# A change to a kernel

A Trainium2 kernel in raw Bass. Each change is traced through the code before it is run; then its result is given, and at the end why.

## The inputs

From the reference program:

~~~python
D_MODEL = 1024
BATCH = 1
SEQ = 256
DEPTH = 2
GRID_W = 64
N_MEM = 256
EPS = 1e-6
POOL_WIDTH = D_MODEL // 2
POOL_GROUPS = 4
POOL_GROUP_W = POOL_WIDTH // POOL_GROUPS
POOL_WINDOWS = (2, 4, 8, 16)
MLA_HEADS = 8
MLA_NOPE = 64
MLA_ROPE = 32
MLA_V = 64
MLA_QK = MLA_NOPE + MLA_ROPE
Q_LORA = D_MODEL // 4
KV_LORA = D_MODEL // 8
ROPE_THETA = 10000.0
Q_BLOCK = 128
W_IN_EVEN = POOL_WIDTH + Q_LORA + KV_LORA + MLA_ROPE
MIX_EVEN = POOL_WIDTH + MLA_HEADS * MLA_V
NA_HEADS = 16
NA_HEAD_DIM = 64
NA_KH = 8
NA_KW = 16
NA_WIDTH = NA_HEADS * NA_HEAD_DIM
MEM_HEADS = 4
MEM_HEAD_DIM = D_MODEL // MEM_HEADS
D_FF = 4 * D_MODEL
N_A = DEPTH // 2
N_B = DEPTH - N_A
D_FF_2 = 2816
D_RNN = 1280
N_GATE_BLOCKS = 5
GATE_BW = D_RNN // N_GATE_BLOCKS
CONV_WIDTH = 4
LRU_C = 8.0
N_HEADS = 16
HEAD_DIM = D_MODEL // N_HEADS
DILATION_PAIRS = ((128, 1), (512, 4), (2048, 16))
N_GROUPS = len(DILATION_PAIRS)
DEEPNORM_ALPHA = float((2 * DEPTH) ** 0.25)
LN_EPS = 1e-5
NEG_INF = -1e30
def setup_inputs(seed=0):
    out = dict(first_inputs(seed))
    for name, value in second_inputs(seed + 1).items():
        if name != "x":
            out[name + "_2"] = value
    return out
def setup_inputs(seed=0):
    import zlib
    import numpy as np
    out = dict(_drawn_inputs(seed))
    spreads = {}
    factors = {'mix_norm_g': 3.968,
     'xattn_norm_g': 8.0,
     'mem_q_g': 8.0,
     'mem_tok_norm_g': 8.0,
     'mem_k_g': 8.0,
     'pool_scale': 4.604,
     'q_lora_g': 8.0,
     'kv_lora_g': 8.0,
     'mla_q_g': 8.0,
     'mla_k_g': 8.0,
     'na_q_g': 8.0,
     'na_k_g': 8.0,
     'na_rpb': 5.233,
     'rg_conv_b_2': 5.529,
     'rg_gate_b_2': 45.699}
    for name, (base, spread) in spreads.items():
        noise = np.random.default_rng([zlib.crc32(name.encode()), seed]).standard_normal(out[name].shape)
        drawn = base * np.exp(spread * noise) if base else spread * noise
        out[name] = __import__('jax').numpy.asarray(drawn.astype(out[name].dtype))
    for name, factor in factors.items():
        out[name] = (out[name] * factor).astype(out[name].dtype)
    return out
~~~

## The kernel

This version passes the check below. Parts that the changes do not touch are left out, as marked.

~~~python
from contextlib import ExitStack
import numpy as np
import concourse.bass as bass
from concourse import mybir
F32 = mybir.dt.float32
F32R = mybir.dt.float32r
ALU = mybir.AluOpType
ACT = mybir.ActivationFunctionType
AX = mybir.AxisListType
P = 128
S = 256
D = 1024
DC = D // P
D_FF = 4096
MEM_HEADS = 4
MLA_HEADS, MLA_NOPE, MLA_ROPE, MLA_QK, MLA_V = 8, 64, 32, 96, 64
NA_HEADS = 16
GRID_W, GRID_H = 64, S // 64
NA_KH, NA_KW = 8, 16
# ... lines 20 to 23 left out
RC = 1280 // P
DILATIONS = (1, 4, 16)
REACH = 128
HEADS = 16
ALPHA = float(4 ** 0.25)
FIRST_MEAN = 4
DVE_RECENTRE = 3
GELU_A, GELU_B = float(np.sqrt(2 / np.pi) * 0.044715), 1 / 0.044715
NEG = -1e30
# ... lines 33 to 38 stand in the diff
    if _l == 1:
        STREAM += [("na_q", 8, 1024, 8), ("na_k", 8, 1024, 8), ("na_v", 8, 1024, 4), ("out_o", 8, 1024, 8)]
    STREAM += [(f"mq{_l}", 8, 1024, 8), (f"mo{_l}", 8, 1024, 8)]
# ... lines 42 to 52 left out
def starts(table, col=1):
    at, out = 0, {}
# ... lines 55 to 63 left out
ACC0 = starts(STREAM, 3)
# ... lines 65 to 75 left out
VEC0 = starts([("mla", 16), ("mq0", 8), ("na", 16), ("mq1", 8)])
ONCE = {"mla": 1, "mq0": 2, "na": 3, "mq1": 4}
PAIR0 = starts([("mla", 4), ("na", 4)])
HEAD0 = starts([("mla", 8), ("mem0", 4), ("na", 16), ("mem1", 4), ("dil", 16)])
# ... lines 80 to 85 stand in the diff
    ("mq1", 2), ("mk", 2), ("cq", 2), ("ckv", 1), ("ps", 4), ("mlaq", 1), ("mlak", 1), ("naq", 1),
    ("nak", 1), ("lng", 48), ("lnb", 48), ("cw", 40), ("cb", 10), ("gb", 20), ("lam", 10), ("poolw", 512)])
NPARAM = sum(n for _, n in PARAMS)
CCOL = starts(CONSTS := [("ident", 128), ("ones", 128), ("pick2", 30), ("pick1", 15), ("rot", 96), ("namask", 64),
                         ("cos", 256), ("sin", 256)])
NCONST = sum(n for _, n in CONSTS)
class Pos:
    def __init__(self, base, i=0, per=0):
        self.base, self.i, self.per = base, i, per
# ... lines 95 to 104 left out
def turns(eng, n, size, first=0, last=0):
    assert n % size == 0
    g = n // size
    first, last = min(first, g), min(last, max(g - first, 0))
# ... lines 109 to 119 left out
def build(nc, dram, out):
    ctx = ExitStack()
    with ctx:
        def sb(name, shape, dt=F32):
            return ctx.enter_context(nc.sbuf_tensor(name, shape, dt))
        def sem(name):
            return ctx.enter_context(nc.semaphore(name))
# ... lines 127 to 131 left out
        spare = sb("spare", [P, DC, S])
# ... lines 133 to 135 left out
        act_hi, act_lo = act_both[:, :, 0, :], act_both[:, :, 1, :]
        big = sb("big", [P, 40, S])
        scr = sb("scr", [P, 2304])
        par = sb("par", [P, NPARAM])
        con = sb("con", [P, NCONST])
        tiny = sb("tiny", [P, 126])
        pt = ctx.enter_context(nc.psum_tensor("pt", [P, 8, 512], F32))
        def chunks(t, k, n):
            return t[:, k:k + n, :].rearrange("p k s -> p (k s)")
        ident = con[:, CCOL["ident"]:CCOL["ident"] + P]
        ones = con[:, CCOL["ones"]:CCOL["ones"] + P]
        def pick(name, c):
            if name == "na":
# ... lines 149 to 155 stand in the diff
        pool_a = chunks(spare, 0, 8).rearrange("p (s g t) -> p s g t", s=2, g=4)
        heads_wide = chunks(spare, 0, 4)[0:HEADS]
        dist = chunks(spare, 0, 8)[:, 0:3 * TRI].rearrange("p (g k) -> p g k", g=3)
        root = scr[:, 1536:1792]
        rstd = scr[:, 1792:2048]
# ... lines 161 to 167 left out
        mean_sum = scr[:, 2048:2304]
        hroot = [scr[:, 0:512], scr[:, 512:1024]]
        act_a = [scr[:, 0:256], scr[:, 256:512]]
# ... lines 171 to 178 stand in the diff
        rsum = [tiny[:, 10:12], tiny[:, 12:14]]
        q_rstd = tiny[:, 84:116].rearrange("p (t h) -> p t h", t=2)
        ln_rest, ln_restsq, ln_var, ln_rs = (tiny[:, c:c + 2] for c in (50, 52, 54, 56))
        warm = tiny[:, 58:59]
        ln_shift = scr[:, 512:768]
        ln_rest_wide = scr[:, 0:S]
        decay, minus_decay = tiny[:, 20:30], tiny[:, 116:126]
        halfb = tiny[:, 30:50]
# ... lines 187 to 192 stand in the diff
            return chunks(y, 2 * p, 2) if 2 * p < DC else chunks(spare, 0, 2)
        def gain(name, k=0, n=1, rows=P):
            return par[0:rows, PCOL[name] + k:PCOL[name] + k + n]
# ... lines 196 to 201 left out
        bias_landed = [sem("bias_landed0"), sem("bias_landed1")]
# ... lines 203 to 208 left out
        acc_free = sem("acc_free")
# ... lines 210 to 226 left out
        vec_sum = sem("vec_sum")
        vec_root = sem("vec_root")
        vec_rstd = sem("vec_rstd")
        spread = sem("spread")
        vec_normed = sem("vec_normed")
        heads_wide_ready = sem("heads_wide_ready")
        q_gained = sem("q_gained")
        k_padded = sem("k_padded")
        rotary_tables = sem("rotary_tables")
        turned = sem("turned")
        rot_cos = sem("rot_cos")
# ... lines 238 to 243 stand in the diff
        group_sum = sem("group_sum")
        probs_ready = sem("probs_ready")
        probs_turned = sem("probs_turned")
# ... lines 247 to 289 left out
        def _(sp):
            few = PCOL["poolw"]
            sp.dma_start(par[:, 0:few], dram["params"][:, 0:few]).then_inc(loaded, 16)
            for n in range(2):
                sp.dma_start(chunks(spare, 4 * n, 4), dram["mem"][:, 4 * n * S:4 * n * S + 4 * S]
                             ).then_inc(mem_landed[n], 16)
                if n == 0:
                    sp.dma_start(raw[:, 0, 0:WIDTH[0]], dram["mem_k"][0, :, :]).then_inc(raw_landed[0], 16)
            for name, n, width, _ in STREAM:
                size = 4 if n % 4 == 0 else n
                for k, i in turns(sp, n, size, first=1):
                    for j in range(size):
# ... lines 302 to 304 left out
                        if u.base >= RING:
                            sp.wait_ge(lo_split, u(1 - RING))
                        if name == "rg":
                            kind, nth = RG_ORDER[k + j]
                            source = dram["rg_" + kind][nth, :, :]
# ... lines 310 to 315 stand in the diff
                            sp.dma_start(par[:, few:], dram["params"][:, few:]).then_inc(more_loaded, 16)
                            sp.dma_start(chunks(x, 0, 8), dram["x"]).then_inc(more_loaded, 16)
            for m in range(DC):
                sp.wait_ge(ln_out, 5 * DC + m + 1)
                sp.dma_start(out[:, m, :], x[:, m, :]).then_inc(stored, 16)
            sp.wait_ge(stored, 16 * DC)
        @block_.tensor
        def _(pe):
# ... lines 324 to 389 left out
            def project_tokens(name, within=None):
                u0, halves = UNIT0[name], CHUNKS[name] // 2
                for n in range(halves):
                    pe.wait_ge(acc_free, ACC0[name] + 2 * n - 2)
                    for q in range(4):
                        u = u0 + 4 * n + q
                        pe.wait_ge(lo_split, u + 1)
                        for kk in range(2):
                            k = 2 * q + kk
                            w = slice(kk * 512, kk * 512 + 512)
                            for t in range(2):
                                ts = slice(t * P, t * P + P)
                                o = pt[:, 2 * n + t, :]
                                nc.tensor.matmul(o, in_hi[:, k, ts], w_hi[:, u % RING, w],
                                                 start=(k == 0), stop=False)
                                nc.tensor.matmul(o, in_lo[:, k, ts], w_hi[:, u % RING, w],
                                                 start=False, stop=False)
                                mm = nc.tensor.matmul(o, in_hi[:, k, ts], w_lo[:, u % RING, w],
                                                      start=False, stop=(k == DC - 1))
                        mm.then_inc(unit_used, 1)
                        if within:
                            within(4 * n + q)
# ... lines 412 to 423 left out
            def vec_sum_of(name, c):
                rows = MLA_QK if name == "mla" else P
                pe.wait_ge(vec_sq, VEC0[name] + c + 1)
                sq = y[0:rows, c % 8, :]
                if c < 8:
                    h, heads = {"na": (2 * c, con[:, CCOL["pick2"] + 14:CCOL["pick2"] + 16]),
                                "mla": (c, ones[0:rows, 0:1])}.get(name, (c // 2, ones[:, 0:1]))
                    n = 2 if name == "na" else 1
                    if name not in ("na", "mla") and c % 2 == 0:
                        return
                    parts = [sq] if name in ("na", "mla") else [y[:, c - 1, :], sq]
                    for t in range(2):
                        for k, part in enumerate(parts):
                            mm = nc.tensor.matmul(pt[:, 7, HEADS * t + h:HEADS * t + h + n],
                                                  part[:, t * P:t * P + P], heads,
                                                  start=(k == 0), stop=(k == len(parts) - 1))
                    mm.then_inc(vec_sum, len(parts))
                else:
                    n = HEADS if name == "na" else MLA_HEADS
                    mm = nc.tensor.matmul(pt[0:n, 6, 0:S], pick(name, c - 8), sq, start=(c == 8), stop=(c == 15))
                    mm.then_inc(vec_sum, 1)
# ... lines 445 to 452 left out
            def spread_pair(name, i, bank):
                n, rows = (HEADS, P) if name == "na" else (MLA_HEADS, MLA_QK)
                for c in range(2):
                    at = 2 * i + c
                    if name == "na":
                        heads = heads_wide[:, at * P:at * P + P]
                    else:
                        heads = ident[0:n, at:at + 1].broadcast_to([n, rows])
                    mm = nc.tensor.matmul(pt[0:rows, bank, c * S:c * S + S], heads, all_rstd[0:n],
                                          start=True, stop=True)
                mm.then_inc(spread, 1)
# ... lines 464 to 471 left out
            def attend(name, heads, score, turn, value, first=None):
                h0 = HEAD0[name]
                for s in range(heads + 3):
# ... lines 475 to 482 stand in the diff
                    if 2 <= s < heads + 2:
                        h = s - 2
                        pe.wait_ge(probs_ready, h0 + h + 1)
# ... lines 486 to 494 left out
            def scores_of(q, k, parts, banks=4):
                def go(h):
                    for t in range(2):
                        for n in range(parts):
                            mm = nc.tensor.matmul(pt[:, h % banks, t * S:t * S + S], q(h, n)[:, t * P:t * P + P],
                                                  k(h, n), start=(n == 0), stop=(n == parts - 1))
                    return mm
                return go
            def turn_full(h):
                pr = probs(h).rearrange("p (t k) -> p t k", t=2)
# ... lines 505 to 509 left out
            def value_64(v, width):
                def go(h):
                    r = 64 * (h % 2)
                    for kt in range(2):
                        at = kt * width + h * 64
                        mm = nc.tensor.matmul(pt[r:r + 64, 7, 0:S], v[:, at:at + 64],
                                              probs_t(h)[:, kt * S:kt * S + S],
                                              start=(kt == 0), stop=(kt == 1))
                    return mm
                return go
# ... lines 520 to 567 left out
            for t in range(2):
                ts = slice(t * P, t * P + P)
# ... lines 570 to 592 left out
            def mla_spread(s):
                if s % 2 == 0 and s < 6:
                    if s == 4:
                        pe.wait_ge(vec_normed, PAIR0["mla"] + 2)
                    if s == 2:
                        pe.wait_ge(vec_normed, PAIR0["mla"] + 1)
# ... lines 599 to 602 left out
            def memory_attention(l):
# ... lines 604 to 607 left out
                def value(h):
                    for n in range(2):
                        for kt in range(2):
                            at = kt * 1024 + h * 256 + n * P
# ... lines 612 to 619 left out
                def score(h):
                    pe.wait_ge(acc_free, ACC0[f"mq{l}"] + 5 + h)
# ... lines 622 to 632 left out
            memory_attention(0)
            mlp(0)
            project("na_q", 8, ins, from_in("mix1"), after=lambda: stats("mix1"),
# ... lines 636 to 657 stand in the diff
            def column_sums(bank, src, start):
                for t in range(2):
                    mm = nc.tensor.matmul(pt[:, bank + t, 0:1], src[:, t * P:t * P + P], ones[:, 0:1],
# ... lines 661 to 667 left out
            def into_layer_norm(name, kc, wait_src, n, first_k=0):
# ... lines 669 to 680 left out
                column_sums(4, spare[:, DC - 1, :], False).then_inc(var_ready, 1)
# ... lines 682 to 743 left out
            def dil_turn(h):
                pr = probs(h)
# ... lines 746 to 758 left out
        def _(act):
# ... lines 760 to 772 left out
            def units(name, upm=1, before=None, after=None, hold=False):
                n = UNITS[name]
                size = 4 * upm if n % 4 == 0 else n
                for k, i in turns(act, n, size, last=1):
                    for j in range(size):
                        if before:
                            act.wait_ge(unit_used, Pos(UNIT0[name] + k + j, i, size)(1))
                            before(Pos(k + j, i, size))
                        if not (hold and k + j == n - 1):
                            split(Pos(UNIT0[name] + k + j + RING, i, size))
                        if after and j % upm == upm - 1:
                            after(Pos((k + j) // upm, i, size // upm))
# ... lines 785 to 790 left out
            def next_input(name):
                def go(m):
                    k = m.base
                    act.wait_ge(acc_free, ACC0[PRODUCER[name]] + k + 1)
                    nc.scalar.activation(in_hi[:, k, :], x[:, k, :], ACT.Copy,
                                         scale=1.0 if name == "b2" else gain(name, k)).then_inc(in_hi_ready, 1)
                return go
            def rms_root(name):
                n = RMS.index(name)
                act.wait_ge(stat_ready, n + 1)
                nc.scalar.activation(root, pt[:, 4, 0:S], ACT.Sqrt, bias=eps, scale=1.0 / D).then_inc(root_ready, 1)
# ... lines 802 to 806 left out
            def mem_k_norms(m):
                g = m.base
                if g < MEM_HEADS:
                    act.wait_ge(acc_free, ACC0["mem_k"] + 2 * g + 2)
# ... lines 811 to 814 left out
                if 1 <= g <= MEM_HEADS:
# ... lines 816 to 818 left out
                    nc.scalar.activation(hroot[(g - 1) % 2][:, 0:S], pt[:, 6 + (g - 1) % 2, 0:S], ACT.Sqrt,
                                         bias=eps, scale=1.0 / 256).then_inc(hroot_ready, 1)
            def vec_square(name, c, at):
                v0, rows = VEC0[name], MLA_QK if name == "mla" else P
                if c >= 8:
                    act.wait_ge(vec_sum, v0 + c - 7)
                nc.scalar.activation(y[0:rows, c % 8, :], big[0:rows, at + c, :], ACT.Square).then_inc(vec_sq, 1)
            def vec_roots(name, width, rows=0):
                act.wait_ge(vec_sum, VEC0[name] + (16 if rows else 8))
                if rows:
                    nc.scalar.activation(all_rstd[0:rows], pt[0:rows, 6, 0:S], ACT.Sqrt, bias=eps[0:rows],
                                         scale=1.0 / width)
                h = MEM_HEADS if rows == 0 else rows
# ... lines 832 to 845 stand in the diff
                    if s >= 4:
                        h = s - 4
                        act.wait_ge(heads_out, h0 + h + 1)
# ... lines 849 to 857 left out
            def exps_plain(h):
                for t in range(2):
                    e = nc.scalar.activation(probs(h)[:, t * S:t * S + S], pt[:, h % 4, t * S:t * S + S], ACT.Exp,
                                             scale=q_rstd[:, t, h:h + 1], bias=nmax[h % 2][:, t:t + 1], accum_out=esum[h % 2][:, t:t + 1])
# ... lines 862 to 869 stand in the diff
                v = sums[h % 2].rearrange("p (g k) -> p g k", g=3)
                for t, r in ((0, slice(0, P)), (1, slice(P, TRI))):
                    e = nc.scalar.activation(v[:, :, r], v[:, :, r], ACT.Exp, bias=nmax[h % 2][:, t:t + 1],
# ... lines 873 to 876 left out
            nc.scalar.activation(sp_t, sp_s, ACT.Exp, scale=-1.0).then_inc(step0, 1)
# ... lines 878 to 885 left out
            act.dma_start(chunks(spare, 0, 8), dram["pool_a"]).then_inc(pool_a_landed, 16)
# ... lines 887 to 891 left out
            act.wait_ge(acc_free, ACC0["in_t"] + 3)
            nc.scalar.activation(chunks(big, 8, 3), chunks(big, 4, 3), ACT.Square).then_inc(hsq_ready, 1)
# ... lines 894 to 913 left out
            for c in range(MLA_HEADS):
                act.wait_ge(acc_free, ACC0["uq"] + c + 1)
                vec_square("mla", c, 4)
                if c == 1:
                    act.wait_ge(mixed, 2)
                    for g in range(4):
                        nc.scalar.activation(act_hi[:, g, :], pt[:, 6 + g // 2, (g % 2) * S:(g % 2) * S + S],
                                             ACT.Copy, scale=gain("ps", g)).then_inc(act_hi_ready, 1)
# ... lines 922 to 934 left out
            act.wait_ge(acc_free, ACC0["out_e"])
# ... lines 936 to 938 left out
            vec_roots("mla", MLA_QK, MLA_HEADS)
            for u in range(3):
                split(Pos(UNIT0["uq"] + RING + u))
# ... lines 942 to 947 stand in the diff
                return pt[:, 7 - 2 * (h % 2), :].rearrange("p (n s) -> p n s", n=2), act_hi[:, 2 * h:2 * h + 2, :], act_lo[:, 2 * h:2 * h + 2, :]
            attend("mla", MLA_HEADS, exps_plain, 512, out_64("mla"))
            units("out_e", after=next_input("xa0"))
            def queries_after(name, norm, gained=False):
                def go(m):
                    root_at(norm)(m)
                    for c in range(3) if m.base == 3 else [m.base - 1] if m.base > 3 else []:
                        act.wait_ge(acc_free, ACC0[name] + c + 1)
                        vec_square("na" if name == "na_q" else name, c, 0)
                        if gained:
                            act.wait_ge(vec_sq, VEC0[name] + c + 1)
# ... lines 959 to 1009 left out
            def keys_after(m):
                c = m.base + DC - 1
                act.wait_ge(acc_free, ACC0["na_q"] + c + 1)
                vec_square("na", c, 0)
            def values_after(m):
                if m.base == 0:
                    keys_after(Pos(DC))
                if m.base == 2:
                    vec_roots("na", 64, HEADS)
# ... lines 1019 to 1036 stand in the diff
            def ln_squares(n):
                def square(k):
                    nc.scalar.activation(spare[:, k, :], y[:, k, :], ACT.Square).then_inc(lnsq_ready, 1)
                def after(m):
# ... lines 1041 to 1050 left out
            def layer_norm(n, held, last=False):
                act.wait_ge(var_done, n + 1)
                nc.scalar.activation(ln_rs, ln_var, ACT.Sqrt, bias=lneps).then_inc(ln_root, 1)
# ... lines 1054 to 1068 left out
            def swiglu(l, f, n):
# ... lines 1070 to 1072 left out
                def half(m):
                    p = Pos(m.base // 2, m.i, m.per // 2)
                    if m.base % 2 == 1:
                        act.wait_ge(act_ready, p.shift(a0)(-1))
                    nc.scalar.activation((act_c if m.base % 2 else act_b)[p.base % 2], pt[:, m.base % 4, S:2 * S],
                                         ACT.Copy).then_inc(half_copied, 1)
# ... lines 1079 to 1090 left out
            def gates(n):
                if n:
                    act.wait_ge(gate_exp, 2 * n)
                for q in range(2):
                    nc.scalar.activation(act_a[q], pt[:, 4 + q, 0:S], ACT.Tanh, scale=0.5,
                                         bias=halfb[:, 2 * n + q:2 * n + q + 1]).then_inc(gate_tanh, 1)
                for q in range(2):
# ... lines 1098 to 1100 left out
                    nc.scalar.activation(act_b[q], pt[:, 6 + q, 0:S], ACT.Tanh, scale=0.5,
                                         bias=halfb[:, RC + c:RC + c + 1]).then_inc(gate_tanh, 1)
            def decays(n):
                act.wait_ge(gate_tanh, 4 * n + 2)
                for q in range(2):
                    c = 2 * n + q
                    nc.scalar.activation(big[:, 20 + c, :], act_a[q], ACT.Tanh, scale=decay[:, c:c + 1],
                                         bias=decay[:, c:c + 1])
                    nc.scalar.activation(lru_a(n)[:, q * S:q * S + S], act_a[q], ACT.Exp, scale=minus_decay[:, c:c + 1],
                                         bias=minus_decay[:, c:c + 1]).then_inc(gate_exp, 1)
# ... lines 1111 to 1165 left out
        def _(dve):
# ... lines 1167 to 1179 left out
            def units(name, upm=1, before=None, after=None, hold=False):
                n, u0 = UNITS[name], UNIT0[name]
                size = 4 * upm if n % 4 == 0 else n
                for k, i in turns(dve, n, size, last=1):
                    for j in range(size):
                        m = Pos((k + j) // upm, i, size // upm)
                        ends = j % upm == upm - 1
                        if before and ends:
                            dve.wait_ge(unit_used, Pos(u0 + k + j, i, size)(1))
                            before(m)
                        if not (hold and k + j == n - 1):
                            split(Pos(u0 + k + j + RING, i, size))
                        if after and ends:
                            if not before:
                                dve.wait_ge(unit_used, Pos(u0 + k + j, i, size)(1))
                            after(m)
# ... lines 1196 to 1210 left out
            def rms_reciprocal(name):
                n = RMS.index(name)
                dve.wait_ge(root_ready, n + 1)
                v.reciprocal(rstd, root).then_inc(rstd_ready, 1)
                dve.wait_ge(rstd_ready, n + 1)
            def scaled_to(t, at, name, base=0):
                def go(m):
                    if m.base == 0 and name:
                        rms_reciprocal(name)
                    v.tensor_tensor(t[:, Pos(at + m.base, m.i, m.per)(), :], pt[:, m.base % 4, 0:S], rstd,
                                    ALU.mult).then_inc(acc_free, 1)
                return go
# ... lines 1223 to 1232 left out
            def vec_reciprocal(name, rows=0):
                dve.wait_ge(vec_root, ONCE[name])
                q = q_rstd[:, :, 0:rows if rows else MEM_HEADS]
                e = v.reciprocal(q, q)
                if rows:
                    e = v.reciprocal(all_rstd[0:rows], all_rstd[0:rows])
                e.then_inc(vec_rstd, 1)
                dve.wait_ge(vec_rstd, ONCE[name])
            def norm_pair(name, i, at, bank, factor=None):
                rows = P if name == "na" else MLA_QK
                dve.wait_ge(spread, PAIR0[name] + i + 1)
                o = chunks(big, at + 2 * i, 2)[0:rows]
                r = pt[0:rows, bank, :]
                if factor is not None:
                    e = v.scalar_tensor_tensor(out=o, in0=o, scalar=factor, in1=r, op0=ALU.mult, op1=ALU.mult)
                else:
                    e = v.tensor_tensor(o, o, r, ALU.mult)
                e.then_inc(vec_normed, 1)
            def tokens(name, dest, width, scaled=True, between=None, after_split=None):
                u0, halves = UNIT0[name], CHUNKS[name] // 2
                for n in range(halves):
                    for q in range(4):
                        split(Pos(u0 + 4 * n + q + RING))
                        if after_split:
                            after_split(4 * n + q)
                    dve.wait_ge(unit_used, u0 + 4 * n + 4)
                    for t in range(2):
                        at = t * width + n * 512
                        if scaled:
                            e = v.tensor_scalar(dest[:, at:at + 512], pt[:, 2 * n + t, :], rcol[:, t:t + 1], None,
                                                ALU.mult)
                        else:
                            e = v.tensor_copy(dest[:, at:at + 512], pt[:, 2 * n + t, :])
                        e.then_inc(acc_free, 1)
                    if between and n == 0:
                        between()
# ... lines 1269 to 1279 left out
            def attend(name, heads, maxes, norms, out_of, first=None):
                h0 = HEAD0[name]
                for s in range(heads + 4):
                    if first:
                        first(s)
                    if 2 <= s < heads + 2:
                        h = s - 2
                        dve.wait_ge(exp_ready, h0 + h + 1)
                        link(v.reciprocal(rsum[h % 2], esum[h % 2]))
                        norms(h).then_inc(probs_ready, 1)
                    if s < heads:
                        dve.wait_ge(scores_ready, h0 + s + 1)
                        maxes(s).then_inc(max_ready, 1)
                    if s >= 4:
                        h = s - 4
                        dve.wait_ge(act_hi_ready, ACT0[name] + h + 1)
                        o, hi, lo = out_of(h)
                        v.tensor_tensor(lo, o, hi.bitcast(F32), ALU.subtract).then_inc(act_ready, 1)
            def norms_full(h):
                for t in range(2):
                    pr = probs(h)[:, t * S:t * S + S]
                    e = v.tensor_scalar(pr, pr, rsum[h % 2][:, t:t + 1], None, ALU.mult)
                return e
            def maxes_plain(h):
                link(v.tensor_reduce(nmax[h % 2], pt[:, h % 4, :].rearrange("p (t k) -> p t k", t=2), AX.X,
                                     ALU.max, negate=True))
                return v.tensor_tensor(nmax[h % 2], nmax[h % 2], q_rstd[:, :, h], ALU.mult)
# ... lines 1307 to 1320 stand in the diff
                    dve.wait_ge(group_sum, h - 1)
                sv = sums[h % 2].rearrange("p (g k) -> p g k", g=3)
                v.scalar_tensor_tensor(out=sv, in0=dist, scalar=slope, in1=pt[:, 3 * (h % 2):3 * (h % 2) + 3, 0:TRI],
                                       op0=ALU.mult, op1=ALU.add).then_inc(biased, 1)
                dve.wait_ge(biased, BIAS0["dil"] + h + 1)
                v.tensor_reduce(nmax[h % 2][:, 0:1], sv[:, :, 0:P], AX.XY, ALU.max, negate=True)
                return v.tensor_reduce(nmax[h % 2][:, 1:2], sv[:, :, P:TRI], AX.XY, ALU.max, negate=True)
            def norms_dil(h):
                dve.wait_ge(group_sum, h + 1)
                for t, r in ((0, slice(0, P)), (1, slice(P, TRI))):
                    pr = probs(h)[:, r]
# ... lines 1332 to 1341 left out
            v.scalar_tensor_tensor(out=gain("nak"), in0=gain("naq"), scalar=0.125, in1=gain("nak"),
                                   op0=ALU.mult, op1=ALU.mult)
# ... lines 1344 to 1403 left out
            for g in range(8):
                dve.wait_ge(turned, g + 1)
                ts = turned_sin[g % 2].rearrange("p (c s) -> p c s", c=2)
# ... lines 1407 to 1410 left out
                v.tensor_tensor(o, o, turned_sin[g % 2], ALU.add).then_inc(rotated, 1)
            vec_reciprocal("mla", MLA_HEADS)
            def mla_norms(s):
                for i in (0, 1) if s == 0 else (s // 2 + 1,) if s in (2, 4) else ():
                    norm_pair("mla", i, 12, 4 + i % 2)
                if s in (3, 5, 7):
                    split(Pos(UNIT0["uq"] + RING + s // 2 - 1))
# ... lines 1418 to 1423 stand in the diff
                return pt[:, 7 - 2 * (h % 2), :].rearrange("p (n s) -> p n s", n=2), act_hi[:, 2 * h:2 * h + 2, :], act_lo[:, 2 * h:2 * h + 2, :]
            attend("mla", MLA_HEADS, maxes_plain, norms_full, out_64("mla"), first=mla_norms)
            units("out_e", before=add_to_x(), after=input_low("xa0", x))
# ... lines 1427 to 1431 left out
            def mlp(l):
                for h in range(2):
                    a0, m0 = ACT0[f"ff1_{l}{h}"], ACC0[f"ff1_{l}{h}"]
                    h0 = HALF0[f"ff1_{l}{h}"]
                    def relu(m):
                        t = act_c[m.base % 2]
                        dve.wait_ge(half_copied, m.shift(h0)(1))
                        v.tensor_tensor(t, pt[:, m.base % 4, 0:S], t, ALU.add).then_inc(acc_free, 1)
# ... lines 1440 to 1443 left out
                        v.scalar_tensor_tensor(out=act_a[m.base % 2], in0=t, scalar=0.0,
                                               in1=rstd, op0=ALU.max, op1=ALU.mult).then_inc(relu_ready, 1)
# ... lines 1446 to 1460 left out
                    else:
                        units(f"ff1_{l}{h}", before=relu)
                    units(f"ff2_{l}{h}", upm=2, before=add_to_x(),
# ... lines 1464 to 1478 stand in the diff
            def into_y(n):
                def go(m):
                    b = m.base
# ... lines 1482 to 1493 left out
                    if b == FIRST_MEAN:
# ... lines 1495 to 1497 left out
                        for k in range(b + 1):
                            v.tensor_tensor(y[:, k, :], y[:, k, :], ln_shift, ALU.add).then_inc(centred, 1)
# ... lines 1500 to 1625 left out
        def _(pool):
            g_ = nc.gpsimd
# ... lines 1628 to 1646 left out
            pool.wait_ge(acc_free, ACC0["in_t"] + 4)
            for h in range(MLA_HEADS):
                g_.tensor_copy(big[64:96, 12 + h, :], big[64:96, 20, :]).then_inc(pool_step, 1)
            pool.wait_ge(rotary_tables, 1)
            for g in range(8):
                pool.wait_ge(turned, g + 1)
                pool.wait_ge(vec_sq, VEC0["mla"] + 2 * g + 2)
# ... lines 1654 to 1657 left out
            g_.tensor_copy(heads_wide.rearrange("p (h d) -> p h d", h=HEADS),
                           ident[0:HEADS, 0:HEADS].unsqueeze(2).broadcast_to([HEADS, HEADS, 64])
                           ).then_inc(heads_wide_ready, 1)
            def relu_square(l, h):
                name = f"ff1_{l}{h}"
                q0 = [(0, 0), (0, 1), (1, 0), (1, 1)].index((l, h)) * 16
                for k, i in turns(pool, 16, 4):
                    for j in range(4):
# ... lines 1666 to 1668 left out
                        g_.tensor_tensor(sq, r, r, ALU.mult).then_inc(sq_tmp, 1)
# ... lines 1670 to 1672 left out
            def lru_lo(p):
                pool.wait_ge(act_hi_ready, ACT0["lru"] + p + 1)
                g_.tensor_tensor(act_lo[:, RC + 2 * p:RC + 2 * p + 2, :], big[:, 2 * p:2 * p + 2, :],
                                 act_hi[:, RC + 2 * p:RC + 2 * p + 2, :].bitcast(F32), ALU.subtract).then_inc(act_ready, 1)
            def swiglu_lo(l, f):
                name = f"fi{l}{f}"
                for k, i in turns(pool, FC, 2):
                    for j in range(2):
                        m = Pos(k + j, i, 2)
                        pool.wait_ge(act_hi_ready, m.shift(ACT0[name])(1))
                        g_.tensor_tensor(act_lo[:, m(), :], act_c[j % 2], act_hi[:, m(), :].bitcast(F32),
                                         ALU.subtract).then_inc(act_ready, 1)
            squares("ff0", x)
# ... lines 1686 to 1695 stand in the diff
            relu_square(1, 1)
            def norm_sums(n):
                for k in range(1, FIRST_MEAN):
# ... lines 1699 to 1703 left out
                for k in range(1, DC - 1):
# ... lines 1705 to 1707 left out
                    g_.tensor_tensor(spare[:, 0, :], spare[:, 0, :], spare[:, k, :], ALU.add).then_inc(sq_sum, 1)
# ... lines 1709 to 1717 left out
                for k in range(DVE_RECENTRE, DC):
                    g_.tensor_tensor(y[:, k, :], y[:, k, :], ln_rest_wide, ALU.subtract).then_inc(recentred, 1)
# ... lines 1720 to 1772 left out
def constants():
# ... lines 1774 to 1779 left out
    half = MLA_ROPE // 2
# ... lines 1781 to 1784 left out
    c0 = np.clip(col - NA_KW // 2, 0, GRID_W - NA_KW)
    window = (col[None] >= c0[:, None]) & (col[None] < c0[:, None] + NA_KW)
    c[:, CCOL["namask"]:CCOL["namask"] + GRID_W] = np.tile(np.where(window, 0, NEG), (2, 1))
# ... lines 1788 to 1810 left out
def windows(rpb):
    out = np.zeros((NA_HEADS, GRID_W, 2 * GRID_H - 1, GRID_W), np.float32)
    rows = rpb[:, NA_KH - GRID_H:NA_KH + GRID_H - 1]
    for c in range(GRID_W):
        c0 = min(max(c - NA_KW // 2, 0), GRID_W - NA_KW)
        at = c0 - c + NA_KW - 1
# ... lines 1817 to 1868 left out
    dram = {name: nc.dram_tensor(f"in_{name}", a.shape, F32, kind="ExternalInput").ap()
            for name, a in arrays.items()}
# ... lines 1871 to 1875 left out
~~~

## The check

Each version is built for the chip and then run in the instruction-level simulator with its race detector on. The run must end, and the outputs must be finite and agree with the reference within bounds. A version can fail by a data race, a semaphore race, a deadlock, NaN or inf, wrong values, a read of memory that it has not written, or a refusal by the build. The simulator fills memory that was never written with NaN and refuses most reads of bytes that still belong to an earlier tile.

## Change 1, to the kernel above

~~~diff
--- before.py
+++ after.py
@@ -33,6 +33,9 @@
 RING = 4
 SLOT = 11 * P
 TRI = 3 * P
+NA_COLS = 32 + NA_KW // 2
+NA_KEYS = GRID_H * NA_COLS
+NA_FROM = (0, GRID_W - NA_COLS)
 STREAM = [("mem_k", 8, 1024, 8), ("mem_v", 8, 1024, 4), ("in_t", 4, 1024, 4), ("in_pool", 4, 1024, 2),
           ("uq", 2, 768, 8), ("ukv", 1, 1024, 6), ("out_e", 8, 1024, 8)]
 for _l in (0, 1):
@@ -80,6 +83,8 @@
 HALF0 = starts([("ff1_00", 16), ("ff1_01", 16), ("ff1_10", 16), ("ff1_11", 16), ("fi00", 2 * FC), ("fi01", 2 * FC),
                 ("fi10", 2 * FC), ("dq", 24), ("fi11", 2 * FC)])
 BIAS0 = {"na": 0, "dil": 16}
+BIAS_BANKS = {"na": 4, "dil": 2}
+NA_BANK = (4, 5, 0, 1)
 LN_ACC = [ACC0[name] for name in ("fo00", "rg_out", "fo01", "fo10", "do", "fo11")]
 PCOL = starts(PARAMS := [
     ("mix0", 8), ("mix1", 8), ("xa0", 8), ("xa1", 8), ("ff0", 8), ("ff1", 8), ("mt", 8), ("mq0", 2),
@@ -149,7 +154,6 @@
                 return con[:, CCOL["pick2"] + 14 - 2 * c:CCOL["pick2"] + 30 - 2 * c]
             return con[0:MLA_QK, CCOL["pick1"] + 7 - c:CCOL["pick1"] + 15 - c]
         rot = con[0:MLA_QK, CCOL["rot"]:CCOL["rot"] + MLA_QK]
-        namask = con[:, CCOL["namask"]:CCOL["namask"] + GRID_W]
         cos = con[0:MLA_QK, CCOL["cos"]:CCOL["cos"] + S]
         sin = con[0:MLA_QK, CCOL["sin"]:CCOL["sin"] + S]
         padded_k = [con[:, CCOL["cos"]:CCOL["cos"] + S], con[:, CCOL["sin"]:CCOL["sin"] + S]]
@@ -171,8 +175,10 @@
         act_b = [scr[:, 512:768], scr[:, 768:1024]]
         act_c = [scr[:, 1024:1280], scr[:, 1280:1536]]
         sums = [scr[:, 0:1152], scr[:, 1152:2304]]
-        na_bias = [scr[:, 1024:1536], scr[:, 1536:2048]]
-        na_sums = [scr[:, 0:512], scr[:, 512:1024]]
+        na_mask = con[:, CCOL["namask"] - GRID_W:CCOL["namask"] + GRID_W]
+        na_stage = [scr[:, 0:512], scr[:, 512:1024]]
+        na_bias = [chunks(spare, 0, 8)[:, c:c + 2 * NA_KEYS] for c in (1024, 1344, 1664, 0, 320, 640)]
+        na_sums = [scr[:, 1024:1024 + 2 * NA_KEYS], scr[:, 1024 + 2 * NA_KEYS:1024 + 4 * NA_KEYS]]
         eps, lneps = tiny[:, 0:1], tiny[:, 1:2]
         nmax = [tiny[:, 2:4], tiny[:, 4:6]]
         esum = [tiny[:, 6:8], tiny[:, 8:10]]
@@ -187,6 +193,9 @@
         sp_t, sp_s, sp_q = tiny[:, 50:60], tiny[:, 60:70], tiny[:, 70:80]
         def probs(h):
             return chunks(y, 2 * (h % 2), 2)
+        def na_window(h, t):
+            v = probs(h)[:, t * S:t * S + S].rearrange("p (r c) -> p r c", r=GRID_H)
+            return v[:, :, NA_FROM[t]:NA_FROM[t] + NA_COLS]
         def probs_t(h):
             return chunks(y, 4 + 2 * (h % 2), 2)
         def lru_a(p):
@@ -238,6 +247,8 @@
         rotated = sem("rotated")
         scores_ready = sem("scores_ready")
         bias_masked = sem("bias_masked")
+        mask_landed = sem("mask_landed")
+        pads_zeroed = sem("pads_zeroed")
         biased = sem("biased")
         max_ready = sem("max_ready")
         exp_ready = sem("exp_ready")
@@ -310,6 +321,26 @@
                         else:
                             source = dram[name][Pos(k + j, i, size)(), :, :]
                         sp.dma_start(raw[:, u.slot(), 0:width], source).then_inc(raw_landed[u.slot()], 16)
+                        if name == "na_q" and k + j == 0:
+                            at = CCOL["namask"]
+                            for r in range(GRID_H):
+                                sp.dma_start(na_mask[32 * r:32 * r + 32].rearrange("p (t c) -> p t c", t=2),
+                                             dram["consts"][0:GRID_W, at:at + GRID_W].rearrange("(t p) c -> p t c", t=2)
+                                             ).then_inc(mask_landed, 16)
+                        if name == "na_k" and k + j < 6:
+                            heads = [k + j]
+                        elif name == "out_o" and k + j == 7:
+                            heads = range(6, NA_HEADS)
+                        else:
+                            heads = []
+                        for h in heads:
+                            if h >= 2:
+                                sp.wait_ge(bias_masked, h - 1)
+                            for r in range(GRID_H):
+                                at = (GRID_H - 1 - r) * GRID_W
+                                sp.dma_start(na_stage[h % 2][32 * r:32 * r + 32].rearrange("p (t k) -> p t k", t=2),
+                                             dram["rpb"][h, :, at:at + S].rearrange("(t p) k -> p t k", t=2)
+                                             ).then_inc(bias_landed[h % 2], 16)
                         if u.base == 1:
                             sp.dma_start(con[:, :], dram["consts"]).then_inc(consts_loaded, 16)
                         if u.base == RING:
@@ -475,8 +506,8 @@
                     if first:
                         first(s)
                     if s < heads:
-                        if name in BIAS0 and s >= 2:
-                            pe.wait_ge(biased, BIAS0[name] + s - 1)
+                        if name in BIAS0 and s >= BIAS_BANKS[name]:
+                            pe.wait_ge(biased, BIAS0[name] + s - BIAS_BANKS[name] + 1)
                         if name not in BIAS0 and s >= 4:
                             pe.wait_ge(exp_ready, h0 + s - 3)
                         score(s).then_inc(scores_ready, 1)
@@ -636,22 +667,38 @@
                     each=sums_behind("na", -2, 3), follows=True)
             project("na_k", 8, ins, each=sums_behind("na", 6, 0), follows=True)
             columns_of_rstd("mix1", 2)
-            project_tokens("na_v", within=lambda i: [vec_sum_of("na", c) for c in ((13, 14), (15,), ())[min(i, 2)]])
-            pe.wait_ge(acc_free, ACC0["na_v"] + 4)
-            pe.wait_ge(vec_rstd, ONCE["na"])
-            pe.wait_ge(heads_wide_ready, 1)
-            spread_pair("na", 0, 2)
+            def na_spread(i):
+                if i >= 2:
+                    pe.wait_ge(vec_normed, PAIR0["na"] + i - 1)
+                spread_pair("na", i, 4 + i % 2)
+            def in_values(i):
+                for c in ((13, 14), (15,), ())[min(i, 2)]:
+                    vec_sum_of("na", c)
+                if i == 4:
+                    pe.wait_ge(vec_rstd, ONCE["na"])
+                    pe.wait_ge(heads_wide_ready, 1)
+                    na_spread(0)
+                    na_spread(1)
+                if i == 6:
+                    na_spread(2)
+                    na_spread(3)
+            project_tokens("na_v", within=in_values)
             def half(h, base):
                 return big[64 * (h % 2):64 * (h % 2) + 64, base + h // 2, :]
-            na_scores = scores_of(lambda h, n: half(h, 0), lambda h, n: half(h, 8), 1, 2)
             def na_score(h):
-                if h % 4 == 0:
-                    pe.wait_ge(vec_normed, PAIR0["na"] + h // 4 + 1)
-                return na_scores(h)
-            def na_spread(s):
-                if s % 4 == 1 and s < 12:
-                    spread_pair("na", s // 4 + 1, 3 + s // 4)
-            attend("na", NA_HEADS, na_score, turn_full, value_64(chunks(big, 16, 8), 1024), first=na_spread)
+                if h == 0:
+                    pe.wait_ge(vec_normed, PAIR0["na"] + 4)
+                if h == 2:
+                    pe.wait_ge(acc_free, ACC0["na_v"] + 4)
+                for t in range(2):
+                    keys = half(h, 8).rearrange("p (r c) -> p r c", r=GRID_H)[:, :, NA_FROM[t]:NA_FROM[t] + NA_COLS]
+                    mm = nc.tensor.matmul(pt[:, NA_BANK[h % 4], t * S:t * S + NA_KEYS], half(h, 0)[:, t * P:t * P + P], keys,
+                                          start=True, stop=True)
+                return mm
+            def na_first(s):
+                if s == 2:
+                    pe.wait_ge(pads_zeroed, 1)
+            attend("na", NA_HEADS, na_score, turn_full, value_64(chunks(big, 16, 8), 1024), first=na_first)
             project("out_o", 8, acts, from_act("na", pair))
             memory_attention(1)
             mlp(1)
@@ -832,14 +879,12 @@
                 nc.scalar.activation(q_rstd[:, :, 0:h],
                                      pt[:, 7, 0:2 * HEADS].rearrange("p (t h) -> p t h", t=2)[:, :, 0:h],
                                      ACT.Sqrt, bias=eps, scale=1.0 / width).then_inc(vec_root, 1)
-            def attend(name, heads, exps, width, out_of, bias_load=None):
+            def attend(name, heads, exps, width, out_of):
                 h0 = HEAD0[name]
                 for s in range(1, heads + 4):
                     if s <= heads:
                         h = s - 1
                         act.wait_ge(max_ready, h0 + h + 1)
-                        if bias_load and h + 2 < heads:
-                            bias_load(h + 2)
                         if h >= 2:
                             act.wait_ge(probs_turned, h0 + h - 1)
                         exps(h).then_inc(exp_ready, 1)
@@ -862,8 +907,8 @@
                 return e
             def exps_biased(h):
                 for t in range(2):
-                    e = nc.scalar.activation(probs(h)[:, t * S:t * S + S], na_sums[h % 2][:, t * S:t * S + S],
-                                             ACT.Exp, bias=nmax[h % 2][:, t:t + 1],
+                    sums_t = na_sums[h % 2][:, t * NA_KEYS:t * NA_KEYS + NA_KEYS]
+                    e = nc.scalar.activation(na_window(h, t), sums_t.rearrange("p (r c) -> p r c", r=GRID_H), ACT.Exp, bias=nmax[h % 2][:, t:t + 1],
                                              accum_out=esum[h % 2][:, t:t + 1])
                 return e
             def exps_dil(h):
@@ -942,6 +987,10 @@
             def out_64(name):
                 def go(h):
                     r, c = 64 * (h % 2), h // 2 + (4 if name == "mla" else 0)
+                    if name == "na":
+                        rows = [a[r:r + 64, c, :].rearrange("p (r t c) -> p r t c", r=GRID_H, t=2)
+                                for a in (act_hi, act_lo)]
+                        return (pt[r:r + 64, 7, 0:S].rearrange("p (t r c) -> p r t c", t=2, r=GRID_H), *rows)
                     return pt[r:r + 64, 7, 0:S], act_hi[r:r + 64, c, :], act_lo[r:r + 64, c, :]
                 return go
             def out_mem(h):
@@ -1019,18 +1068,7 @@
             units("na_q", after=queries_after("na_q", "mix1"))
             units("na_k", after=keys_after)
             units("na_v", after=values_after)
-            def na_bias_load(h):
-                if h >= 2:
-                    act.wait_ge(biased, h - 1)
-                for t in range(2):
-                    for r2 in range(2):
-                        r = 2 * t + r2
-                        at = (GRID_H - 1 - r) * GRID_W
-                        act.dma_start(na_bias[h % 2][64 * r2:64 * r2 + 64, t * S:t * S + S],
-                                      dram["rpb"][h, :, at:at + S]).then_inc(bias_landed[h % 2], 16)
-            na_bias_load(0)
-            na_bias_load(1)
-            attend("na", NA_HEADS, exps_biased, 512, out_64("na"), bias_load=na_bias_load)
+            attend("na", NA_HEADS, exps_biased, 512, out_64("na"))
             units("out_o", after=next_input("xa1"))
             memory_attention(1)
             mlp(1)
@@ -1307,14 +1345,20 @@
             def maxes_na(h):
                 dve.wait_ge(bias_masked, h + 1)
                 for t in range(2):
-                    ts = slice(t * S, t * S + S)
-                    e = v.scalar_tensor_tensor(out=na_sums[h % 2][:, ts], in0=pt[:, h % 2, ts],
-                                               scalar=q_rstd[:, t, h:h + 1], in1=na_bias[h % 2][:, ts],
+                    ts = slice(t * NA_KEYS, t * NA_KEYS + NA_KEYS)
+                    e = v.scalar_tensor_tensor(out=na_sums[h % 2][:, ts], in0=pt[:, NA_BANK[h % 4], t * S:t * S + NA_KEYS],
+                                               scalar=q_rstd[:, t, h:h + 1],
+                                               in1=na_bias[h % 6][:, ts],
                                                op0=ALU.mult, op1=ALU.add)
                 e.then_inc(biased, 1)
                 dve.wait_ge(biased, BIAS0["na"] + h + 1)
                 return v.tensor_reduce(nmax[h % 2], na_sums[h % 2].rearrange("p (t k) -> p t k", t=2), AX.X,
                                        ALU.max, negate=True)
+            def norms_na(h):
+                for t in range(2):
+                    pr = na_window(h, t)
+                    e = v.tensor_scalar(pr, pr, rsum[h % 2][:, t:t + 1], None, ALU.mult)
+                return e
             def maxes_dil(h):
                 slope = float(2.0 ** (-8.0 * (h + 1) / HEADS))
                 if h >= 2:
@@ -1418,6 +1462,10 @@
             def out_64(name):
                 def go(h):
                     r, c = 64 * (h % 2), h // 2 + (4 if name == "mla" else 0)
+                    if name == "na":
+                        rows = [a[r:r + 64, c, :].rearrange("p (r t c) -> p r t c", r=GRID_H, t=2)
+                                for a in (act_hi, act_lo)]
+                        return (pt[r:r + 64, 7, 0:S].rearrange("p (t r c) -> p r t c", t=2, r=GRID_H), *rows)
                     return pt[r:r + 64, 7, 0:S], act_hi[r:r + 64, c, :], act_lo[r:r + 64, c, :]
                 return go
             def out_mem(h):
@@ -1464,15 +1512,23 @@
                           after=input_low(("mix1", "b2")[l], x) if h == 1 else None)
             memory_attention(0)
             mlp(0)
-            units("na_q", after=scaled_to(big, 0, "mix1"))
+            def columns_first(v):
+                return v.rearrange("p (r t c) -> p t r c", r=GRID_H, t=2)
+            def na_queries(m):
+                if m.base == 0:
+                    rms_reciprocal("mix1")
+                v.tensor_tensor(big[:, m.base, :].rearrange("p (t r c) -> p t r c", t=2, r=GRID_H),
+                                columns_first(pt[:, m.base % 4, 0:S]), columns_first(rstd), ALU.mult).then_inc(acc_free, 1)
+            units("na_q", after=na_queries)
             units("na_k", after=scaled_to(big, 8, None))
             columns("mix1", 3)
-            tokens("na_v", chunks(big, 16, 8), 1024, between=lambda: vec_reciprocal("na", HEADS))
-            def na_norms(s):
-                if s == 0 or (s % 4 == 1 and s < 12):
-                    i = (s + 3) // 4
-                    norm_pair("na", i, 8, 2 + i, gain("nak"))
-            attend("na", NA_HEADS, maxes_na, norms_full, out_64("na"), first=na_norms)
+            def key_norms(q):
+                if q in (5, 7):
+                    for i in (q - 5, q - 4):
+                        norm_pair("na", i, 8, 4 + i % 2, gain("nak"))
+            tokens("na_v", chunks(big, 16, 8), 1024, between=lambda: vec_reciprocal("na", HEADS),
+                   after_split=key_norms)
+            attend("na", NA_HEADS, maxes_na, norms_na, out_64("na"))
             units("out_o", before=add_to_x(), after=input_low("xa1", x))
             memory_attention(1)
             mlp(1)
@@ -1686,10 +1742,27 @@
             relu_square(0, 0)
             relu_square(0, 1)
             squares("mix1", x)
+            pool.wait_ge(mask_landed, 64)
             for h in range(NA_HEADS):
                 pool.wait_ge(bias_landed[h % 2], 64 * (h // 2 + 1))
-                b = na_bias[h % 2].rearrange("p (q c) -> p q c", c=GRID_W)
-                g_.tensor_tensor(b, b, namask.unsqueeze(1).broadcast_to([P, 8, GRID_W]), ALU.add).then_inc(bias_masked, 1)
+                if h == 3:
+                    pool.wait_ge(vec_sum, VEC0["na"] + 16)
+                    for n in range(2):
+                        for t in range(2):
+                            v = probs(n)[:, t * S:t * S + S].rearrange("p (r c) -> p r c", r=GRID_H)
+                            e = g_.memset(v[:, :, NA_COLS:GRID_W] if t == 0 else v[:, :, 0:NA_FROM[1]], 0.0)
+                    e.then_inc(pads_zeroed, 1)
+                    pool.wait_ge(spread, PAIR0["na"] + 4)
+                if h >= 6:
+                    pool.wait_ge(biased, BIAS0["na"] + h - 5)
+                for t in range(2):
+                    staged = na_stage[h % 2][:, t * S:t * S + S].rearrange("p (r c) -> p r c", r=GRID_H)
+                    at, c0 = t * NA_KEYS, NA_FROM[t]
+                    mask = na_mask[:, t * GRID_W + c0:t * GRID_W + c0 + NA_COLS]
+                    e = g_.tensor_tensor(na_bias[h % 6][:, at:at + NA_KEYS].rearrange("p (r c) -> p r c", r=GRID_H),
+                                         staged[:, :, c0:c0 + NA_COLS],
+                                         mask.unsqueeze(1).broadcast_to([P, GRID_H, NA_COLS]), ALU.add)
+                e.then_inc(bias_masked, 1)
             squares("xa1", x)
             squares("ff1", x)
             relu_square(1, 0)
~~~

### Trace

1. The hunks, in order.
   - Constants: NA_COLS = 32 + 8 = 40, NA_KEYS = 160, NA_FROM = (0, 24). BIAS_BANKS and NA_BANK = (4, 5, 0, 1) are new.
   - `namask` is replaced by `na_mask`, 128 columns of `con` that also cover the last 64 columns of `rot`.
   - `na_stage` is scr 0:1024. `na_bias` is six slots of 320 columns in `spare`. `na_sums` is scr 1024:1664.
   - `na_window` is a view of `probs`. Semaphores `mask_landed` and `pads_zeroed` are new.
   - SP loads the mask at na_q unit 0, heads 0 to 5 at na_k units 0 to 5, and heads 6 to 15 at out_o unit 7.
   - PE: the bank-reuse wait changes, the na spreads move into the na_v projection, and scores go to NA_BANK over 160 keys.
   - ACT: its bias loads go, the exps read `na_sums` into the window, and `out_64` reorders.
   - DVE: new maxes, norms, query order and `out_64`, and key norms inside `tokens`.
   - Pool: waits for the mask, memsets the pads, and adds stage plus mask into `na_bias[h % 6]`.

2. Geometry. Query tile t holds columns 32t to 32t+31 of four rows, with partition = 32r + c. For column 31, c0 = 23 and the window is 23..38, inside 0..39. For column 32, c0 = 24; for column 63, c0 = 48 and the window ends at 63. All of these lie inside 24..63, so 40 columns suffice. The mask DMA puts consts row 32t+p on partition 32r+p, slot t, which matches.

3. Is `rot` still in use when the mask lands? It feeds the MLA rotation. SP reaches na_q unit 0 only after `sp.wait_ge(lo_split, u(1 - RING))`, a count reached inside the mlp(0) stream, after PE has passed MLA. This closes. The 64 mask columns before namask lie inside rot's 96.

4. Does head 0's stage overwrite live scr? SP issues na_k unit 0 after the split of na_q unit 4. DVE emits that split after `units("na_q", ...)` has gone through unit 0, hence after PE's ff2_01, which consumed every relu result held in act_a. The printed chain closes it. The `rstd` range 1792:2048 is untouched by `na_sums`, which ends at 1664. `root` starts at 1536 and is read by `rms_reciprocal("mix1")`, followed by a wait on rstd_ready, before any sum is written.

5. The slots in `spare`. Heads 0, 1 and 2 use columns 1024:1344, 1344:1664 and 1664:1984. Heads 3, 4 and 5 use 0:320, 320:640 and 640:960. `heads_wide` is chunks 0 to 3, columns 0:1024 on 16 partitions, and PE reads it in `spread_pair`. Heads 3 to 5 must therefore wait for the spreads that read their columns, and the Pool code waits for all spreads: `pool.wait_ge(spread, PAIR0["na"] + 4)` under `if h == 3`. Where `squares` writes is left out, so nothing is concluded about spare before head 0.

6. The order of SP against Pool by hand. SP emits, per head, `if h >= 2: sp.wait_ge(bias_masked, h - 1)`. Pool increments `bias_masked` once per head, after both adds.
   - na_k unit 0: head 0, no wait. Unit 1: head 1, no wait.
   - Unit 2: head 2, bias_masked >= 1, Pool head 0.
   - Unit 3: head 3, >= 2, Pool head 1.
   - Unit 4: head 4, >= 3, Pool head 2. Pool heads 0 to 2 need only `mask_landed` 64 (four DMAs of 16) and their `bias_landed` counts, 64, 64 and 128. They complete.
   - Unit 5: `if name == "na_k" and k + j < 6` gives heads = [5], which waits for >= 4, that is, Pool head 3.

7. What does Pool head 3 need? Before its adds it waits for `vec_sum` at VEC0["na"] + 16 and `spread` at PAIR0["na"] + 4. PE makes the last three column sums in `in_values`: i = 0 gives c = 13 and 14, and i = 1 gives c = 15. Pairs 0 and 1 are spread at i = 4, pairs 2 and 3 at i = 6. `within(4 * n + q)` is called after the matmuls of that na_v unit, which follow `pe.wait_ge(lo_split, u + 1)`. So head 3 needs na_v units 0 to 6 loaded and split, after na_k units 6 and 7.

8. Could those units already be on chip when SP stands at head 5? The weight load `sp.dma_start(raw[:, u.slot(), 0:width], source)` sits in the same SP stream. Head 5's wait comes directly after unit 5's load, before the load of unit 6. No unit past na_k 5 has been issued. No other engine is shown loading na_k or na_v units into `raw`. The ring of four lets SP lead, but only in program order, and its own wait stops it here.

9. Could `turns` move unit 5 elsewhere? na_k has 8 units in size 4: the peeled turn k = 0 and the turn k = 4. Unit 5 is k = 4, j = 1. Its body is left out, but `Pos(k + j, i, size)` walks units in order, and the second turn has one trip whether unrolled or looped. The emission at k + j == 5 stands.

10. The cycle: SP at na_k unit 5 waits for bias_masked 4. Pool head 3 waits for vec_sum +16 and spread +4. The PE sums that Pool needs come behind PE's wait for lo_split of na_k unit 6. The split waits for raw unit 6, which SP issues after its wait. Head 4 at unit 4 does not close such a cycle, since it needs only three masks.

11. Remaining places. Heads 6 to 15 at out_o unit 7: head 15 needs bias_masked 14, Pool head 13, hence eight biased heads. The attention needs no unit after out_o 3, so that stretch has no cycle. Score banks 4 and 5 are guarded by vec_normed +4, and 0 and 1 by acc_free +4. Reuse at s = 4 waits for biased 1. The pads are columns 40:64 for t = 0 and 0:24 for t = 1, zeroed after vec_sum +16 (y squares read), and PE waits for `pads_zeroed` at s == 2.

12. Operand legality. The Vector and Scalar views have at most three free dimensions, and each Vector instruction here takes at most one tensor input from PSUM, as the Trainium skill's PSUM page requires. Pool touches only SBUF. The key operand of the matmul is [64, 4, 40] against a 160-column output inside one bank. The Trainium skill does not say how the builder compares these shapes, and nothing printed refuses it.

13. Weighing. The cycle of step 10 rests wholly on printed waits and program order, and holds on every schedule. Nothing earlier was shown to fail; the unseen `squares` target is only an open point. The forecast is a deadlock: SP stops at head 5's staging wait, and the weights that would release it are never loaded.

Verdict before the run: it deadlocks (chance of passing: 3 in 100).

### Result

The version deadlocked.

~~~text
DeadlockException: Deadlock detected!
simulate(): machine quiescent with 31 timeline(s) still parked — deadlock:
  core 0 I-12064: parked on SemWait { wait: SyncWait { sync_type: semaphore, id: 110, ant_name: Some("raw_landed1"), wait_mode: sem_ge_imm, wait_value: Some(528), wait_reg: None }, receive_overhead_ns: 4 }
  core 0 I-15301: parked on SemWait { wait: SyncWait { sync_type: semaphore, id: 113, ant_name: Some("hi_split"), wait_mode: sem_ge_imm, wait_value: Some(130), wait_reg: None }, receive_overhead_ns: 7 }
  core 0 I-18188: parked on SemWait { wait: SyncWait { sync_type: semaphore, id: 136, ant_name: Some("vec_sum"), wait_mode: sem_ge_imm, wait_value: Some(40), wait_reg: None }, receive_overhead_ns: 35 }
[cut]
~~~

## Trying a fix

Step 10 names this cycle. `vec_sum` 40 is VEC0["na"] 24 plus 16, Pool's head-3 wait; `raw_landed1` 528 and `hi_split` 130 are likely na_k unit 6, never loaded. The message is cut. Head 5 must be staged after the weights that release head 3.

~~~diff
--- before.py
+++ after.py
@@ -328,8 +328,8 @@
                                              dram["consts"][0:GRID_W, at:at + GRID_W].rearrange("(t p) c -> p t c", t=2)
                                              ).then_inc(mask_landed, 16)
-                        if name == "na_k" and k + j < 6:
+                        if name == "na_k" and k + j < 5:
                             heads = [k + j]
                         elif name == "out_o" and k + j == 7:
-                            heads = range(6, NA_HEADS)
+                            heads = range(5, NA_HEADS)
                         else:
                             heads = []
~~~

Heads 0 to 4 need at most bias_masked 3, which Pool reaches without the spreads. Head 5 now follows out_o unit 7, past na_v unit 6 and the out_o 1 split that precedes key_norms(5), so head 3 can finish. Stage parity and the 64-per-head counts stay the same. The risk is a hidden race, chiefly the left-out `squares` target against the bias slots in `spare`, since the deadlock stopped the run before attention. Passing is likely. Chance of passing: 79 in 100.

The patched version passed the check.

The pass confirms that head 5's early staging closed the cycle, and that no hidden race in `spare` stopped this version; the patched version was not run on a chip. The patch cures the fault: the copies and waits stay, and only the place of head 5 moves. It gives up staging head 5 during na_k, so five heads rather than six go early.

## Why change 1 failed

The rule comes from the code: an engine's later instructions cannot pass its unmet wait, so a load queued behind the wait cannot help to release it. Before the change the bias loads stood in ACT's stream, after `units("na_v", after=values_after)`, and the printed lines of SP's weight stream had no wait on Pool's masks. The waits are real semaphore waits, so a chip would hang too (not run).

The trace in hindsight. The forecast was right, and steps 6, 8 and 10 decided it.

Step 7 stops too early. `na_spread(2)` waits for `vec_normed`, which `key_norms(5)` supplies after `split(Pos(u0 + 4 * n + q + RING))` at n = 1, q = 1, the split of out_o unit 1. Head 3 therefore needs that unit too, beyond na_v unit 6. Out_o unit 7 lies behind it, so the patched version is safe there as well.

Step 4 is false in "after `units("na_q", ...)` has gone through unit 0": in the loop, `split(Pos(u0 + k + j + RING, i, size))` comes before `after(m)`, so the split of na_q unit 4 is emitted before the `unit_used` wait that belongs to `after(m)` of unit 0. Its ordering also leans on the left-out bodies of `split` and the squaring loop.

Step 9 leans on the left-out body of `turns`. Step 13 is therefore false in "rests wholly on printed waits and program order": the bodies of `split` and `project`, on which step 10 leans, are left out too. Step 5 left the target of `squares` open; the patched version keeps those slots and meets no race there. The trace named no second fault.

To carry over. When loads that wait on another engine's progress are inserted into a shared load stream, follow each wait to the last load of that stream that its release needs, and check that this load is issued before the wait.
